# A change to a kernel

A Trainium2 kernel in Tile. Each change is traced through the code before it is run; then its result is given, and at the end why.

## The inputs

From the reference program:

~~~python
D_MODEL = 1024
BATCH = 1
SEQ = 256
DEPTH = 4
N_MIXERS = 3
MEM_LEN = 256
BLOCK = 128
ROPE_THETA = 10000.0
NEG = -1e30
LN_EPS = 1e-5
RMS_EPS = 1e-6
A_HEADS = 16
A_KV_HEADS = 4
A_HEAD_DIM = 64
A_WINDOW = 128
LRU_WIDTH = D_MODEL
LRU_BLOCKS = 4
LRU_BLOCK_W = LRU_WIDTH // LRU_BLOCKS
LRU_CONV = 4
LRU_C = 8.0
C_HEADS = 8
C_NOPE = 128
C_ROPE = 64
C_V = 128
C_Q_RANK = 384
C_KV_RANK = 256
X_HEADS = 4
X_HEAD_DIM = D_MODEL // X_HEADS
D_FF = 2816
FFN_CONV = 3
ALPHA = (2.0 * DEPTH) ** 0.25
BETA = (8.0 * DEPTH) ** -0.25
N_A = (DEPTH + 2) // 3
N_B = (DEPTH + 1) // 3
N_C = DEPTH // 3
DEPTH_2 = 1
PLE_DIM = 256
EPS = 1e-6
RET_HEADS = 4
RET_QK_DIM = 256
RET_V_DIM = 512
RET_CHUNK = 128
RET_ROPE_BASE = 10000.0
DIL_GROUPS = ((128, 1), (512, 4), (2048, 16))
DIL_SLOTS = 8
DIL_HEAD_DIM = 64
DIL_BLOCK = 128
ROPE_THETA_2 = 500000.0
ROPE_DIM = DIL_HEAD_DIM // 4
D_FF_2 = 4 * D_MODEL
RET_QK_W = RET_HEADS * RET_QK_DIM
RET_V_W = RET_HEADS * RET_V_DIM
def setup_inputs(seed=0):
    out = dict(first_inputs(seed))
    for name, value in second_inputs(seed + 1).items():
        if name != "x":
            out[name + "_2"] = value
    return out
def setup_inputs(seed=0):
    import zlib
    import numpy as np
    out = dict(_drawn_inputs(seed))
    spreads = {}
    factors = {'a_sinks': 4.031,
     'b_conv_b': 6.298,
     'b_b_rgate': 8.0,
     'b_b_igate': 8.0,
     'c_q_norm': 8.0,
     'c_kv_norm': 8.0,
     'f_conv_b': 8.0,
     'b_gate_2': 8.0,
     'g_post_mix_2': 4.082,
     'g_pre_mlp_2': 13.184,
     'g_post_mlp_2': 19.523,
     'g_pre_ple_2': 33.207,
     'b_ple_gate_2': 64.0,
     'g_post_ple_2': 25.633}
    for name, (base, spread) in spreads.items():
        noise = np.random.default_rng([zlib.crc32(name.encode()), seed]).standard_normal(out[name].shape)
        drawn = base * np.exp(spread * noise) if base else spread * noise
        out[name] = __import__('jax').numpy.asarray(drawn.astype(out[name].dtype))
    for name, factor in factors.items():
        out[name] = (out[name] * factor).astype(out[name].dtype)
    return out
~~~

## The kernel

This version passes the check below. Parts that the changes do not touch are left out, as marked.

~~~python
import math
from contextlib import ExitStack
import numpy as np
import concourse.bass as bass
import concourse.tile as tile
from concourse import mybir
from concourse.masks import make_identity
from concourse._compat import with_exitstack
F32 = mybir.dt.float32
F32R = mybir.dt.float32r
I32 = mybir.dt.int32
AF = mybir.ActivationFunctionType
ALU = mybir.AluOpType
AX = mybir.AxisListType.X
P = 128
D = 1024
T = 256
NT = 2
KD = D // P
DEPTH = 4
ALPHA = (2.0 * DEPTH) ** 0.25
LN_EPS = 1e-5
RMS_EPS = 1e-6
DFF = 2816
NFT = DFF // P
NEG = -1e30
GELU_A = 0.044715
GELU_S = math.sqrt(2.0 / math.pi)
TWO_PI = 2.0 * math.pi
def _parts(v, n, bits=12):
    out = []
    for _ in range(n):
        e = math.floor(math.log2(abs(v)))
        q = 2.0 ** (e - bits + 1)
        p = math.floor(v / q) * q
        out.append(p)
        v -= p
    return out
PI_PARTS = _parts(TWO_PI, 3)
PI_PARTS[2] = float(np.float32(TWO_PI - PI_PARTS[0] - PI_PARTS[1]))
LAG = 8
PIECE = 512
SPLIT = (2, 3)
SPLIT2 = (1, 1)
S_BUFS = {"e": 4, "q": 3, "p": 3, "pT": 4, "o": 1}
PS_BUFS = {"acc": 2, "po": 1, "tq": 1, "sc": 2, "tr": 2}
def col(n):
    return slice(n * 512, n * 512 + 512)
def tok(t):
    return slice(t * P, (t + 1) * P)
class Cols:
    def __init__(self, net, src, K, ncol):
        self.net, self.src, self.K, self.ncol = net, src, K, ncol
        self.kpu = 1024 // ncol
        self.kpr = 2 * self.kpu
        self.got, self.raws = {}, {}
    def load(self, k, pieces=1):
        net, ncol = self.net, self.ncol
        k0 = k // self.kpr * self.kpr
        if k0 not in self.raws:
            n = min(self.kpr, self.K - k0)
            r = self.raws[k0] = net.raw.tile([P, 2048], F32, tag="raw", name=net.nm("raw"))
            src = self.src(k0, n)
            dst = r[:, : n * ncol]
            if len(src.shape) == 3:
                dst, m = dst.rearrange("p (a n) -> p a n", a=n), n // pieces
                for x in range(0, n, m):
                    net.nc.sync.dma_start(dst[:, x : x + m], src[:, x : x + m])
            else:
                dst = dst.rearrange("p (a g n) -> p a g n", a=n, g=src.shape[2])
                for g in range(src.shape[2]):
                    net.nc.sync.dma_start(dst[:, :, g], src[:, :, g])
        return self.raws[k0], k0
    def get(self, k):
        if k not in self.got:
            net, ncol = self.net, self.ncol
            r, k0 = self.load(k)
# ... lines 78 to 86 left out
                    self.got[k0 + u + i] = (h[:, c], l[:, c])
        return self.got[k]
class Cat:
    def __init__(self, tiles):
        self.tiles = tiles
    def __getitem__(self, ix):
        a, k, b = ix
        return self.tiles[k // 4][a, k % 4, b]
class Skew:
    def __init__(self, depth=1):
        self.depth, self.todo = depth, []
    def unit(self, first, second):
        first()
        if len(self.todo) == self.depth:
            self.pop()
        self.todo.append([second])
    def then(self, f):
        self.todo[-1].append(f)
    def pop(self):
        for f in self.todo.pop(0):
            f()
    def flush(self):
        while self.todo:
            self.pop()
class Net:
    def __init__(self, ctx, tc, I, out, stop=None):
        self.ctx, self.tc, self.I, self.out, self.stop = ctx, tc, I, out, stop
        self.nc = tc.nc
        self.cnt = 0
        self.phase = "start"
    def nm(self, s):
        self.cnt += 1
        return f"{self.phase}.{s}_{self.cnt}"
    def pool(self, name, bufs, ctx=None, **kw):
        return (ctx or self.ctx).enter_context(self.tc.tile_pool(name=name, bufs=bufs, **kw))
    def s(self, tag, shape, dt=F32):
        return self.sp.tile([P] + list(shape), dt, tag=tag, name=self.nm(tag), bufs=S_BUFS[tag])
    def tiny(self, tag, shape):
        return self.tp.tile([P] + list(shape), F32, tag=tag, name=self.nm(tag))
    def wtile(self):
        return (self.wp.tile([P, 1024], F32R, tag="wh", name=self.nm("wh")),
                self.wp.tile([P, 1024], F32R, tag="wl", name=self.nm("wl")))
    def ps(self, tag, shape=(512,)):
        return self.pp.tile([P] + list(shape), F32, tag=tag, name=self.nm(tag), bufs=PS_BUFS[tag])
    def accs(self, t):
        return [self.ps("po"), self.ps("tq")] if t else [self.ps("acc"), self.ps("acc")]
    def vec(self, src, tag, pool=None):
        t = (pool or self.gb).tile([P, D], F32, tag=tag, name=self.nm("vec"))
        self.nc.sync.dma_start(t[:, : src.shape[0]], src.partition_broadcast(P))
        return t
    def split(self, src, hi, lo):
        self.nc.scalar.activation(hi, src, AF.Copy)
        self.nc.vector.tensor_sub(lo, src, hi.bitcast(F32))
    def cols(self, W, c0, ncol, K=KD):
        Wr = W.rearrange("(a p) n -> p a n", p=P)
        return Cols(self, lambda k0, n: Wr[:, k0 : k0 + n, c0 : c0 + ncol], K, ncol)
    def mm_nat(self, ps, Th, Tl, k, t, w, start, stop, csel=None):
        wh, wl = w
        if csel is not None:
            wh, wl = csel(wh), csel(wl)
        mm = self.nc.tensor.matmul
        mm(ps, Th[:, k, tok(t)], wh, start=start, stop=False)
        mm(ps, Th[:, k, tok(t)], wl, start=False, stop=False)
        mm(ps, Tl[:, k, tok(t)], wh, start=False, stop=stop)
    def mm_T(self, ps, w, cs, rh, rl, start, stop):
        wh, wl = w
        mm = self.nc.tensor.matmul
        mm(ps, wh[:, cs], rh, start=start, stop=False)
        mm(ps, wh[:, cs], rl, start=False, stop=False)
        mm(ps, wl[:, cs], rh, start=False, stop=stop)
    def proj_nat(self, ps, Th, Tl, t, cols, csel=None):
        for k in range(cols.K):
            self.mm_nat(ps, Th, Tl, k, t, cols.get(k), k == 0, k == cols.K - 1, csel)
    def proj_T(self, ps, cols, c0, Th, Tl):
        for k in range(cols.K):
            self.mm_T(ps, cols.get(k), slice(c0, c0 + P), Th[:, k, :], Tl[:, k, :], k == 0, k == cols.K - 1)
    def transp(self, src, n=4, tag="tr"):
        ps = self.ps(tag, (n, P))
        for j in range(n):
            self.nc.tensor.transpose(ps[:, j], src[:, j * P : (j + 1) * P], self.ident)
        return ps
    def T_split(self, src, hi, lo, n=4):
        self.split(self.transp(src, n), hi, lo)
    def rsqrt(self, v, n, eps):
        r = self.tiny("rs0", [1])
        self.nc.vector.tensor_scalar(r, v, 1.0 / n, eps, ALU.mult, ALU.add)
        o = self.tiny("rs1", [1])
        self.nc.gpsimd.tensor_tensor(o, r, self.mhalf, ALU.pow)
        return o
    def to_xT(self, t, n, src):
        sl = (slice(None), slice(4 * n, 4 * n + 4), tok(t))
        self.T_split(src, self.xTh[sl], self.xTl[sl])
    def new_xT(self):
        self.xTh = self.xp.tile([P, KD, T], F32R, tag="xTh", name=self.nm("xTh"))
        self.xTl = self.xp.tile([P, KD, T], F32R, tag="xTl", name=self.nm("xTl"))
    def new_oT(self):
        return (self.op.tile([P, KD, T], F32R, tag="oTh", name=self.nm("oTh")),
                self.op.tile([P, KD, T], F32R, tag="oTl", name=self.nm("oTl")))
    def ln(self, t, ps, g, b, xT=True):
        nc = self.nc
        x = self.x[t]
# ... lines 188 to 200 left out
    def steps(self, K, lag, split):
        def kn(t):
            m = K - split[t]
            return [(t, k, n) for k in range(m) for n in range(2)] + [(t, k, n) for n in range(2) for k in range(m, K)]
        a, b = kn(0), kn(1)
        out, i = a[: 2 * lag], 0
        for i in range(2 * K):
            out += a[2 * lag + i : 2 * lag + i + 1] + b[i : i + 1]
        return out
    def out_proj(self, cols, Th, Tl, tail, lag=LAG, split=SPLIT):
        K = cols.K
        acc, left = {}, [2 * K, 2 * K]
        for t, k, n in self.steps(K, min(lag, K), split):
            if t not in acc:
                acc[t] = self.accs(t)
            self.mm_nat(acc[t][n], Th, Tl, k, t, cols.get(k), k == 0, k == K - 1, lambda a: a[:, col(n)])
            left[t] -= 1
            if not left[t]:
                tail(t, acc[t])
    def ln_tail(self, i, j, xT=True):
        g = self.vec(self.I["ln_g"][i, j], "g")
        b = self.vec(self.I["ln_b"][i, j], "b")
        made = []
        def tail(t, ps):
            if not made and xT:
                self.new_xT()
                made.append(1)
            self.ln(t, ps, g, b, xT)
        return tail
    def setup(self):
        nc, I = self.nc, self.I
        self.const = self.pool("const", 1)
        self.raw = self.pool("raw", 3)
        self.wp = self.pool("w", 8)
        self.xp = self.pool("x", 1)
        self.gb = self.pool("gb", 1)
# ... lines 237 to 239 left out
        self.ident = self.const.tile([P, P], F32, name="ident")
        make_identity(nc, self.ident)
        self.mhalf = self.const.tile([P, 1], F32, name="mhalf")
        nc.vector.memset(self.mhalf, -0.5)
        self.x = [self.xp.tile([P, D], F32, tag=f"x{t}", name=f"x{t}") for t in range(NT)]
# ... lines 245 to 249 left out
        self.first.load(4)
        self.new_xT()
        self.x_xT(0)
    def x_xT(self, t):
        for n in range(2):
            self.to_xT(t, n, self.x[t][:, col(n)])
    def memkv(self, mp):
        nc, I = self.nc, self.I
        mT = [Cat([mp.tile([P, 4, T], F32R, tag=t, name=self.nm("memT")) for t in tags])
              for tags in (("kT", "mT1"), ("mT2", "mT3"))]
        for t in range(NT):
            for n in range(2):
                m = self.s("e", [512])
                nc.sync.dma_start(m, I["mem"][0, tok(t), col(n)])
                sl = (slice(None), slice(0, 4), tok(t))
                self.split(self.transp(m, 4, "tq"), mT[0].tiles[n][sl], mT[1].tiles[n][sl])
        self.memk = self.memp.tile([P, KD, T], F32, name="memk")
        self.memv = self.memp.tile([P, 2, D], F32, name="memv")
        W = I["mem_w_kv"]
        for p in range(4):
            w = self.cols(W, p * 256, 256)
            for j in range(2):
                ps = self.ps("acc", (T,))
                self.proj_T(ps, w, j * P, *mT)
                nc.scalar.activation(self.memk[:, 2 * p + j], ps, AF.Copy)
        for n in range(2):
            w = self.cols(W, D + n * 512, 512)
            for t in range(NT):
                ps = self.ps("acc")
                self.proj_nat(ps, *mT, t, w)
                nc.scalar.activation(self.memv[:, t, col(n)], ps, AF.Copy)
    def cross(self, i):
        nc, I = self.nc, self.I
        oTh, oTl = self.new_oT()
        ws = [self.cols(I["x_w_q"][i], n * 512, 512) for n in range(2)]
        sc = 256.0 ** -0.5
        def query(t, n):
            ps = self.ps("acc")
            self.proj_nat(ps, self.xTh, self.xTl, t, ws[n])
            q = self.s("e", [512])
            nc.scalar.activation(q, ps, AF.Copy)
            pt = self.transp(q, 4, "tq")
            qT = self.s("q", [4, P])
            nc.vector.tensor_copy(qT, pt)
            return qT
        def attn(t, n, qT):
            p = self.s("p", [2, T])
            def scores():
                pss = self.ps("sc", (2, T))
                for h in range(2):
                    for k in range(2):
                        nc.tensor.matmul(pss[:, h], qT[:, 2 * h + k], self.memk[:, 4 * n + 2 * h + k],
                                         start=k == 0, stop=k == 1)
                nm = self.tiny("nm", [2])
                nc.vector.tensor_reduce(nm, pss, AX, ALU.max)
                nc.vector.tensor_scalar_mul(nm, nm, -sc)
                sm = self.tiny("den", [2])
                for h in range(2):
                    nc.scalar.activation(p[:, h], pss[:, h], AF.Exp, bias=nm[:, h : h + 1], scale=sc,
                                         accum_out=sm[:, h : h + 1])
                rs = self.tiny("rd", [2])
                nc.vector.reciprocal(rs, sm)
                for h in range(2):
                    nc.vector.tensor_scalar_mul(p[:, h], p[:, h], rs[:, h : h + 1])
            def values():
                pT = self.s("pT", [2, 2, P])
                pt = self.transp(p.rearrange("p a n -> p (a n)"))
                nc.scalar.activation(pT.rearrange("p a b n -> p (a b) n"), pt, AF.Copy)
                po = self.ps("po", (4, P))
                for h in range(2):
                    for dt in range(2):
                        for m in range(2):
                            c = (2 * n + h) * 256 + dt * P
                            nc.tensor.matmul(po[:, 2 * h + dt], self.memv[:, m, c : c + P], pT[:, h, m],
                                             start=m == 0, stop=m == 1)
                sl = (slice(None), slice(4 * n, 4 * n + 4), tok(t))
                self.split(po, oTh[sl], oTl[sl])
            return scores, values
        sk = Skew()
        todo = [(t, n) for t in range(NT) for n in range(2)]
        qs = [query(*todo[0])]
        for x, tn in enumerate(todo):
            if x + 1 < len(todo):
                qs.append(query(*todo[x + 1]))
            sk.unit(*attn(*tn, qs[x]))
        sk.flush()
        self.phase += "o"
        self.out_proj(self.cols(I["x_w_o"][i], 0, D), oTh, oTl, self.ln_tail(i, 1))
    def ffn_cols(self, i):
        nc, I = self.nc, self.I
        rows = self.s("p", [4, P])
        for k in range(3):
            nc.sync.dma_start(rows[:44, k], I["f_conv_w"][i, k].rearrange("(f p) -> f p", p=P))
        nc.sync.dma_start(rows[:44, 3], I["f_conv_b"][i].rearrange("(f p) -> f p", p=P))
        ps = self.ps("tr", (4, 44))
        for k in range(4):
            nc.tensor.transpose(ps[:, k], rows[:44, k], self.ident[:44, :44])
        c = self.rp.tile([P, 4, 44], F32, tag="cols", name=self.nm("cols"))
        nc.vector.tensor_copy(c, ps)
        return c
    def nat_chunk(self, ws, t, dst, func=AF.Copy):
        out = []
        for w in ws:
            ps = self.ps("acc")
            self.proj_nat(ps, self.xTh, self.xTl, t, w)
            a = dst[:, len(out)]
            self.nc.scalar.activation(a, ps, func)
            out.append(a)
        return out
    def ffn(self, i, cc, pool):
        nc, I = self.nc, self.I
        W = I["f_w_up"][i]
        NPR = NFT // 2
        acc = {}
        def conv(ps, b, p):
            hc = self.s("e", [2, T])
            for j in range(2):
                f = b * NFT + 2 * p + j
                nc.scalar.activation(hc[:, j], ps[j], AF.Identity, bias=cc[:, 3, f : f + 1], scale=cc[:, 2, f : f + 1])
                for s in (1, 2):
                    nc.vector.scalar_tensor_tensor(hc[:, j, s:], ps[j][:, : T - s], cc[:, 2 - s, f : f + 1],
                                                   hc[:, j, s:], ALU.mult, ALU.add)
            return hc
        def glu(g, u):
            th = self.s("p", [2, T])
            nc.scalar.activation(th, g, AF.Tanh, scale=0.5)
            nc.vector.scalar_tensor_tensor(g, th, 1.0, g, ALU.add, ALU.mult)
            nc.vector.scalar_tensor_tensor(u, g, 0.5, u, ALU.mult, ALU.mult)
            hi, lo = self.s("q", [2, T], F32R), self.s("pT", [2, T], F32R)
            self.split(u, hi, lo)
            return hi, lo
        def up(p):
            gu = []
            for b in range(2):
                w = self.cols(W, b * DFF + p * 256, 256)
                pss = []
                for j in range(2):
                    ps = self.ps(("sc", "tr")[j], (T,))
                    self.proj_T(ps, w, j * P, self.xTh, self.xTl)
                    pss.append(ps)
                gu.append(conv(pss, b, p))
            return glu(*gu)
        def nat_up(nat, p):
            gu = []
            for b in range(2):
                ps = self.ps(("sc", "tr")[b], (2, T))
                for t in range(NT):
                    for j in range(2):
                        c = (2 * p + j) * P
                        nc.tensor.transpose(ps[:, j, tok(t)], nat[t][b][:, c : c + P], self.ident)
                gu.append(conv([ps[:, 0], ps[:, 1]], b, p))
            return glu(*gu)
        def down(p, w, hl, t):
            if p == 0:
                acc[t] = self.accs(t)
            for j in range(2):
                k = 2 * p + j
                for n in range(2):
                    self.mm_nat(acc[t][n], *hl, j, t, w.get(j), k == 0, k == NFT - 1, lambda a, n=n: a[:, col(n)])
        def wdown(p):
            return self.cols(I["f_w_down"][i, p * 256 : (p + 1) * 256], 0, D, 2)
        LAST = 3 if i < DEPTH - 1 else 4
        hl = {}
        def flush(p):
            if p < NPR - LAST:
                w = wdown(p)
                for t in range(NT):
                    down(p, w, hl[p], t)
        with self.tc.tile_pool(name=f"nat{i}", bufs=1) as np_:
            ws = [self.cols(W, b * DFF, 512) for b in range(2)]
            nat = [self.nat_chunk(ws, t, np_.tile([P, 2, 512], F32, name=self.nm("nat"))) for t in range(NT)]
# ... lines 421 to 428 left out
            def tail(t, ps):
                lnt(t, ps)
                if t == 0:
                    self.new_xT()
                self.pre_norm(t, g)
        flush(0)
        flush(2)
        for p in range(4, NPR):
            hl[p] = up(p)
            flush(1 if p == 4 else p - 2)
        flush(NPR - 2)
        flush(NPR - 1)
        self.down_end(acc, [wdown(p) for p in range(NPR - LAST, NPR)], [hl[p] for p in range(NPR - LAST, NPR)], tail)
    def down_end(self, acc, ws, hl, tail, split=SPLIT2):
        n_k = 2 * len(ws)
        left = [2 * n_k, 2 * n_k]
        for t, k, n in self.steps(n_k, n_k, split):
            self.mm_nat(acc[t][n], *hl[k // 2], k % 2, t, ws[k // 2].get(k % 2), False, k == n_k - 1,
                        lambda a: a[:, col(n)])
            left[t] -= 1
            if not left[t]:
                tail(t, acc[t])
    def rope(self, x, H, t, outs=None):
        nc = self.nc
        a, b = self.s("e", [H, 64]), self.s("e", [H, 64])
        C = self.ropeC[:, t, None, :].to_broadcast([P, H, 64])
# ... lines 455 to 464 left out
    def swa(self, j, mp):
        nc, I = self.nc, self.I
        W = I["a_w_qkv"][j]
        oTh, oTl = self.new_oT()
        sinks = mp.tile([P, 16], F32, tag="sinks", name=self.nm("sinks"))
        nc.sync.dma_start(sinks, I["a_sinks"][j].partition_broadcast(P))
        kT = mp.tile([P, 4, T], F32, tag="kT", name=self.nm("kT"))
        v = mp.tile([P, 2, 256], F32, tag="v", name=self.nm("v"))
        wkv = self.cols(W, 1024, 512) if j else self.first
        wq = [self.cols(W, n * 512, 512) for n in range(2)]
        def kv(t):
            ps = self.ps("acc")
            self.proj_nat(ps, self.xTh, self.xTl, t, wkv)
            nc.scalar.activation(v[:, t], ps[:, 256:512], AF.Copy)
            kd = self.s("q", [4, 2, 64])
            self.rope(ps[:, 0:256].rearrange("p (h d) -> p h d", d=64), 4, t, [kd[:, :, 0], kd[:, :, 1]])
            pt = self.transp(kd.rearrange("p a b d -> p (a b d)"), 4, "tq")
            nc.scalar.activation(kT[:, :, tok(t)], pt, AF.Copy)
        def q(t, c):
            ps = self.ps("acc")
            self.proj_nat(ps, self.xTh, self.xTl, t, wq[c])
            r = self.rope(ps.rearrange("p (h d) -> p h d", d=64), 8, t)
            qT = self.s("q", [4, P])
            nc.scalar.activation(qT, self.transp(r.rearrange("p h d -> p (h d)"), 4, "tq"), AF.Copy)
            return qT
        sk = Skew()
        def attn(t, c, qT):
            nk = (t + 1) * P
            nh = 512 // nk
            nkt = t + 1
            mask = self.mask[:, 256 - nk : 256]
            den = self.tiny("den", [4, 2])
            nm = self.tiny("nm", [4, 2])
            snk = sinks[:, 8 * c : 8 * c + 8].rearrange("p (a b) -> p a b", b=2)
            po = []
            def group(i0, par):
                r0 = 64 * par
                sm = self.s("p", [nh, nk])
                def scores():
                    ps = self.ps("sc", (nh, nk))
                    for x in range(nh):
                        g = (8 * c + 2 * (i0 + x)) // 4
                        nc.tensor.matmul(ps[:, x], qT[r0 : r0 + 64, i0 + x, :], kT[r0 : r0 + 64, g, :nk],
                                         start=True, stop=True)
                    nc.vector.scalar_tensor_tensor(sm, ps, 0.125, mask[:, None, :].to_broadcast([P, nh, nk]),
                                                   ALU.mult, ALU.add)
                    mx = self.tiny("mx", [nh])
                    nc.vector.tensor_reduce(mx, sm, AX, ALU.max)
                    nmx = nm[:, i0 : i0 + nh, par]
                    nc.vector.tensor_tensor(mx, mx, snk[:, i0 : i0 + nh, par], ALU.max)
                    nc.vector.tensor_scalar_mul(nmx, mx, -1.0)
                    for x in range(nh):
                        nc.scalar.activation(sm[:, x], sm[:, x], AF.Exp, bias=nm[:, i0 + x, par : par + 1],
                                             accum_out=den[:, i0 + x, par : par + 1])
                def values():
                    if not po:
                        po.append(self.ps("po", (8, 64)))
                    pT = self.s("pT", [nh, nkt, P])
                    pt = self.transp(sm.rearrange("p a n -> p (a n)"))
                    nc.scalar.activation(pT.rearrange("p a b n -> p (a b) n"), pt, AF.Copy)
                    for x in range(nh):
                        h = 2 * (i0 + x) + par
                        g = (8 * c + h) // 4
                        for kt in range(nkt):
                            nc.tensor.matmul(po[0][:, h], pT[:, x, kt], v[:, kt, g * 64 : g * 64 + 64],
                                             start=kt == 0, stop=kt == nkt - 1)
                return scores, values
            def finish():
                es = self.tiny("es", [4, 2])
                nc.vector.tensor_add(es, nm, snk)
                nc.scalar.activation(es, es, AF.Exp)
                nc.vector.tensor_add(den, den, es)
                rd = self.tiny("rd", [8])
                nc.vector.reciprocal(rd, den.rearrange("p a b -> p (a b)"))
                o = self.s("o", [8, 64])
                nc.vector.tensor_mul(o, po[0], rd[:, :, None].to_broadcast([P, 8, 64]))
                sl = (slice(None), slice(4 * c, 4 * c + 4), tok(t))
                self.T_split(o.rearrange("p h d -> p (h d)"), oTh[sl], oTl[sl])
            for i0 in range(0, 4, nh):
                for par in range(2):
                    sk.unit(*group(i0, par))
            sk.then(finish)
        kv(0)
        if j:
            q00 = q(0, 0)
            kv(1)
        else:
            self.x_xT(1)
            kv(1)
            q00 = q(0, 0)
        attn(0, 0, q00)
        q01 = q(0, 1)
        attn(0, 1, q01)
        q10 = q(1, 0)
        attn(1, 0, q10)
        q11 = q(1, 1)
        attn(1, 1, q11)
        sk.flush()
        return oTh, oTl
    def lru(self, j, mp):
        nc, I = self.nc, self.I
        rows = self.s("p", [P])
        vecs = [I["b_conv_w"][j, k] for k in range(4)] + [I[n][j] for n in ("b_conv_b", "b_b_rgate", "b_b_igate", "b_lambda")]
        for n, v in enumerate(vecs):
            nc.sync.dma_start(rows[8 * n : 8 * n + 8], v.rearrange("(f p) -> f p", p=P))
        psr = self.ps("tr", (64,))
        nc.tensor.transpose(psr, rows[:64], self.ident[:64, :64])
        cc = mp.tile([P, 8, 8], F32, name=self.nm("cc"))
        nc.vector.tensor_copy(cc.rearrange("p a b -> p (a b)"), psr)
        half = mp.tile([P, 2, 8], F32, name=self.nm("half"))
        nc.vector.tensor_scalar_mul(half, cc[:, 5:7], 0.5)
        lam = cc[:, 7]
        c4, e = mp.tile([P, 8], F32, name=self.nm("c4")), self.tiny("es", [8])
# ... lines 578 to 585 left out
        u = mp.tile([P, 8, T], F32, name=self.nm("u"))
        uh, ul = self.new_oT()
        W = I["b_w_in"][j]
        ws = [self.cols(W, D + n * 512, 512) for n in range(2)]
        nat = [self.nat_chunk(ws, t, mp.tile([P, 2, 512], F32, tag="am"[t], name=self.nm("nat"))) for t in range(NT)]
# ... lines 591 to 603 left out
        def gate_w(name):
            Wg = I[name][j].rearrange("h (a p) n -> p (h a) n", p=P)
            return Cols(self, lambda k0, n: Wg[:, k0 : k0 + n], 8, 256)
        wr, wi = gate_w("b_w_rgate"), gate_w("b_w_igate")
        am = {}
        def gates(hb):
            if hb % 2 == 0:
                am[hb // 2] = [mp.tile([P, 4, T], F32, tag=n, name=self.nm(n)) for n in "am"]
# ... lines 612 to 630 left out
        def scan(x):
            a, m = am[x]
            m2 = m.rearrange("p a n -> p (a n)")
            nc.scalar.activation(m2, m2, AF.Sqrt, scale=-1.0)
            for y in range(2):
                uf = u[:, 4 * x + 2 * y : 4 * x + 2 * y + 2]
                mf = m[:, 2 * y : 2 * y + 2]
                nc.vector.scalar_tensor_tensor(mf, uf, 0.5, mf, ALU.mult, ALU.mult)
                for z in range(2):
                    nc.vector.tensor_tensor_scan(uf[:, z], a[:, 2 * y + z], mf[:, z], 0.0, ALU.mult, ALU.add)
        def gelu(p):
            w = self.cols(W, p * 256, 256)
            ps = self.ps(("acc", "po", "acc", "tq")[p], (2, T))
            for q in range(2):
                self.proj_T(ps[:, q], w, q * P, self.xTh, self.xTl)
            g = self.s("e", [2, T])
            nc.scalar.activation(g, ps, AF.Square)
            nc.vector.scalar_tensor_tensor(g, g, 1.0 / GELU_A, ps, ALU.add, ALU.mult)
            nc.scalar.activation(g, g, AF.Tanh, scale=GELU_S * GELU_A)
            nc.vector.scalar_tensor_tensor(g, g, 1.0, ps, ALU.add, ALU.mult)
            return g
# ... lines 652 to 666 left out
    def mla(self, j, mp):
        nc, I = self.nc, self.I
# ... lines 669 to 671 left out
        cq = mp.tile([P, 2, 3, T], F32R, name=self.nm("cq"))
        ckv = mp.tile([P, 2, 2, T], F32R, name=self.nm("ckv"))
        krT = mp.tile([P, T], F32, name=self.nm("krT"))
# ... lines 675 to 689 left out
        v = self.xp.tile([P, 2, D], F32, tag="xTh", name=self.nm("v"))
# ... lines 691 to 693 left out
        def shared(hf):
            wq = self.cols(Wq, hf * 768, 768, 3)
            wkv = self.cols(Wkv, hf * 1024, 1024, 2)
            qrT = mp.tile([P, 2, 2, P], F32, tag="qrT", name=self.nm("qrT"), bufs=1)
# ... lines 698 to 708 left out
        def head(hl, wq, wkv):
            ps = self.ps("acc", (2, T))
            self.proj_T(ps[:, 0], wq, hl * 192, cq[:, 0], cq[:, 1])
            self.proj_T(ps[:, 1], wkv, hl * 256, ckv[:, 0], ckv[:, 1])
            qk = self.s("q", [2, T])
            nc.scalar.activation(qk, ps, AF.Copy)
            return qk
        def attn(h, qk, qrT):
            hl = h % 4
            r0 = 64 * (hl % 2)
            p = self.s("p", [384])
            def scores():
                pss = self.ps("sc", (384,))
                for t in range(NT):
                    o = pss[:, t * P : t * P + (t + 1) * P]
                    nk = (t + 1) * P
                    nc.tensor.matmul(o, qk[:, 0, tok(t)], qk[:, 1, :nk], start=True, stop=False)
                    nc.tensor.matmul(o, qrT[r0 : r0 + 64, t, hl // 2], krT[r0 : r0 + 64, :nk], start=False, stop=True)
                nc.vector.scalar_tensor_tensor(p, pss, sc, self.mask[:, 128:512], ALU.mult, ALU.add)
                nm, den, rd = (self.tiny(x, [2]) for x in ("nm", "den", "rd"))
                cs = [slice(t * P, t * P + (t + 1) * P) for t in range(NT)]
                for t in range(NT):
                    nc.vector.tensor_reduce(nm[:, t : t + 1], p[:, cs[t]], AX, ALU.max)
                nc.vector.tensor_scalar_mul(nm, nm, -1.0)
                for t in range(NT):
                    nc.scalar.activation(p[:, cs[t]], p[:, cs[t]], AF.Exp, bias=nm[:, t : t + 1],
                                         accum_out=den[:, t : t + 1])
                nc.vector.reciprocal(rd, den)
                for t in range(NT):
                    nc.vector.tensor_scalar_mul(p[:, cs[t]], p[:, cs[t]], rd[:, t : t + 1])
            def values():
                pT = self.s("pT", [3, P])
                nc.scalar.activation(pT, self.transp(p, 3), AF.Copy)
                pT2 = pT.rearrange("p a n -> p (a n)")
                po = self.ps("po", (T,))
                nc.tensor.matmul(po, v[:, 0, h * P : (h + 1) * P], pT2[:, 0:256], start=True, stop=False)
                nc.tensor.matmul(po[:, P:], v[:, 1, h * P : (h + 1) * P], pT2[:, 256:384], start=False, stop=True)
                self.split(po, oTh[:, h], oTl[:, h])
            return scores, values
        sk = Skew()
        ready = []
        for hf in range(2):
            wq, wkv, qrT = shared(hf)
            for hl in range(4):
                ready.append((4 * hf + hl, head(hl, wq, wkv), qrT))
                if len(ready) > 1:
                    sk.unit(*attn(*ready.pop(0)))
        sk.unit(*attn(*ready.pop(0)))
        sk.flush()
        return oTh, oTl
    def block1(self):
        I = self.I
        n = 0
        with ExitStack() as c2:
# ... lines 763 to 766 left out
            self.ropeC = cp.tile([P, 2, 64], F32, name="ropeC")
            self.ropeS = cp.tile([P, 2, 64], F32, name="ropeS")
            self.mask = cp.tile([P, 512], F32, name="mask")
            for t, nme in ((self.ropeC, "rope_c"), (self.ropeS, "rope_s"), (self.mask, "mask")):
                self.nc.sync.dma_start(t, I[nme])
            for i in range(DEPTH):
                kind, j = i % 3, i // 3
                self.phase = f"b{i}" + ("swa", "lru", "mla")[kind]
                with self.tc.tile_pool(name=f"m{i}", bufs=1) as mp:
                    oT = (self.swa, self.lru, self.mla)[kind](j, mp)
                    if i == 0:
                        self.phase = "memkv"
                        self.memkv(mp)
                self.phase = f"b{i}mo"
                W = I[("a_w_o", "b_w_o", "c_w_o")[kind]][j]
                self.out_proj(self.cols(W, 0, D), *oT, self.ln_tail(i, 0))
                n += 1
                if n == self.stop:
                    return True
                self.phase = f"b{i}x"
                cc = self.ffn_cols(i)
                self.cross(i)
                n += 1
                if n == self.stop:
                    return True
                if i == DEPTH - 1:
                    self.phase = "ang"
                    self.cp = self.pool("c2", 1, side="right")
                    self.angles()
                self.phase = f"b{i}f"
                with self.tc.tile_pool(name=f"pre{i}", bufs=1) as pool:
                    self.ffn(i, cc, pool)
                n += 1
                if n == self.stop:
                    return True
    def row_rsqrt(self, parts, n):
        ss = self.tiny("ss", [2])
        for i, a in enumerate(parts):
            junk = self.s("p", [512])
            self.nc.scalar.activation(junk, a, AF.Square, accum_out=ss[:, i : i + 1])
        v, o = self.tiny("rs0", [2]), self.tiny("rs1", [1])
        self.nc.vector.tensor_scalar(v[:, 0:1], ss[:, 0:1], 1.0 / n, RMS_EPS, ALU.mult, ALU.add)
        self.nc.vector.scalar_tensor_tensor(v[:, 1:2], ss[:, 1:2], 1.0 / n, v[:, 0:1], ALU.mult, ALU.add)
        self.nc.gpsimd.tensor_tensor(o, v[:, 1:2], self.mhalf, ALU.pow)
        return o
    def pre_norm(self, t, g):
        x = self.x[t]
        r = self.row_rsqrt([x[:, col(0)], x[:, col(1)]], D)
        for n in range(2):
            u = self.s("pT", [512])
            self.nc.vector.scalar_tensor_tensor(u, x[:, col(n)], r, g[:, col(n)], ALU.mult, ALU.mult)
            self.to_xT(t, n, u)
    def post_norm(self, t, ps, g):
        x = self.x[t]
        us = [self.s("pT", [512]) for _ in range(2)]
        r = self.row_rsqrt(ps, D)
        for n in range(2):
            self.nc.vector.tensor_mul(us[n], ps[n], g[:, col(n)])
        for n in range(2):
            self.nc.vector.scalar_tensor_tensor(x[:, col(n)], us[n], r, x[:, col(n)], ALU.mult, ALU.add)
    def norms_tail(self, post, pre):
        gp = self.vec(self.I[post][0], "g")
        gn = self.vec(self.I[pre][0], "b")
        made = []
        def tail(t, ps):
            if not made:
                self.new_xT()
                made.append(1)
            self.post_norm(t, ps, gp)
            self.pre_norm(t, gn)
        return tail
    def angles(self):
        nc, I = self.nc, self.I
        NA = T + 16
        pb = self.s("e", [T], I32)
        nc.sync.dma_start(pb, I["positions_2"][0].partition_broadcast(P))
        pc = self.cp.tile([P, 2], I32, name="posc")
        for t in range(NT):
            nc.sync.dma_start(pc[:, t : t + 1], I["positions_2"][0, tok(t)].unsqueeze(1))
        fr = self.cp.tile([P, 9], F32, name="freqs")
# ... lines 847 to 857 left out
        def nearest(o, a, m):
            nc.vector.tensor_scalar(o, a, 1.0 / TWO_PI, m, ALU.mult, ALU.add)
            nc.vector.tensor_scalar_add(o, o, -m)
        def less(k, part, a):
            nc.vector.scalar_tensor_tensor(r, k, -part, a, ALU.mult, ALU.add)
# ... lines 863 to 873 left out
        self.sin = self.cp.tile([P, NA], F32, name="sin")
        self.cos = self.cp.tile([P, NA], F32, name="cos")
        nc.scalar.activation(self.sin, r, AF.Sin)
        nc.scalar.activation(self.cos, ab, AF.Sin, bias=hp, scale=-1.0)
        self.dC = self.cp.tile([P, 2, 2, 8], F32, name="dC")
        self.dS = self.cp.tile([P, 2, 2, 8], F32, name="dS")
# ... lines 880 to 884 left out
    def b2(self, tag, shape):
        return self.bp.tile([P] + list(shape), F32, tag=tag, name=self.nm(tag))
    def o4(self, tag="o"):
        b = {"o": 2, "ya": 1}[tag]
        return (self.op.tile([P, 4, T], F32R, tag=tag + "h", name=self.nm(tag + "h"), bufs=b),
                self.op.tile([P, 4, T], F32R, tag=tag + "l", name=self.nm(tag + "l"), bufs=b))
    def dil_proj(self, sp):
        nc = self.nc
        W = self.I["w_in_2"][0]
        def cols(c0):
            Wr = W[:, c0 : c0 + 1536].rearrange("(a p) (g s n) -> p a g s n", p=P, g=3, s=4)
            return Cols(self, lambda k0, n: Wr[:, k0 : k0 + n, :, sp, :], KD, 384)
        kT, qT, v = self.b2("B", [3, T]), self.b2("C", [3, T]), self.b2("A", [2, 384])
# ... lines 898 to 914 left out
        for t in range(NT):
            ps = self.ps("acc", (384,))
            self.proj_nat(ps, self.xTh, self.xTl, t, wv)
            nc.scalar.activation(v[:, t], ps, AF.Copy)
        return qT, kT, v
    def dil_attn(self, sp, qkv, yh, yl, sk):
        nc = self.nc
        qT, kT, v = qkv
        def tile(t):
            nkt = t + 1
            nk = nkt * P
            parts = ((0, 1, 2),) if t == 0 else ((0, 1), (2,))
            den = self.tiny("den", [2, 2])
            po = []
            def slot(h):
                r0 = 64 * h
                sms = []
                def scores():
                    mxs = self.tiny("mx", [2])
                    for i, gs in enumerate(parts):
                        ps = self.ps("sc", (len(gs), nk))
                        for x, g in enumerate(gs):
                            nc.tensor.matmul(ps[:, x], qT[r0 : r0 + 64, g, tok(t)], kT[r0 : r0 + 64, g, :nk],
                                             start=True, stop=True)
                        sm = self.s("p", [len(gs), nk])
                        nc.vector.scalar_tensor_tensor(sm, ps, 0.125, self.dmask[:, gs[0] : gs[-1] + 1, T - nk :],
                                                       ALU.mult, ALU.add)
                        sms.append(sm.rearrange("p g n -> p (g n)"))
                        nc.vector.tensor_reduce(mxs[:, i : i + 1], sms[i], AX, ALU.max)
                    nm = self.tiny("nm", [1])
                    if t:
                        nc.vector.tensor_tensor(mxs[:, 0:1], mxs[:, 0:1], mxs[:, 1:2], ALU.max)
                    nc.vector.tensor_scalar_mul(nm, mxs[:, 0:1], -1.0)
                    for i in range(len(parts)):
                        nc.scalar.activation(sms[i], sms[i], AF.Exp, bias=nm, accum_out=den[:, h, i : i + 1])
                def values():
                    if not po:
                        po.append(self.ps("po", (2, 64)))
                    m = 0
                    for i, gs in enumerate(parts):
                        n = len(gs) * nkt
                        pT = self.s("pT", [n, P])
                        nc.scalar.activation(pT, self.transp(sms[i], n), AF.Copy)
                        for x in range(n):
                            g, kt = gs[x // nkt], x % nkt
                            nc.tensor.matmul(po[0][:, h], pT[:, x], v[:, kt, g * P + r0 : g * P + r0 + 64],
                                             start=m == 0, stop=m == 3 * nkt - 1)
                            m += 1
                return scores, values
            def finish():
                rd = self.tiny("rd", [2])
                if t:
                    nc.vector.tensor_add(den[:, :, 0], den[:, :, 0], den[:, :, 1])
                nc.vector.reciprocal(rd, den[:, :, 0])
                o = self.s("o", [2, 64])
                nc.vector.tensor_mul(o, po[0], rd[:, :, None].to_broadcast([P, 2, 64]))
                pt = self.transp(o.rearrange("p h d -> p (h d)"), 1)
                self.split(pt[:, 0], yh[:, sp, tok(t)], yl[:, sp, tok(t)])
            for h in range(2):
                sk.unit(*slot(h))
            sk.then(finish)
        for t in range(NT):
            tile(t)
    def gate_proj(self, c0, b, tag, ptag):
        nc = self.nc
        sg = [self.b2(tag, [D]) for _ in range(NT)]
        for n in range(2):
            w = self.cols(self.I["w_in_2"][0], c0 + n * 512, 512)
            bb = self.s("o", [512])
            nc.sync.dma_start(bb, b[col(n)].partition_broadcast(P))
            for t in range(NT):
                ps = self.ps(ptag)
                self.proj_nat(ps, self.xTh, self.xTl, t, w)
                o = sg[t][:, col(n)]
                nc.vector.tensor_add(o, ps, bb)
                nc.scalar.activation(o, o, AF.Tanh, scale=0.5)
        return sg
    def ret_proj(self, h):
        nc = self.nc
        W = self.I["w_in_2"][0]
        out = []
        for c0, tag in ((0, "C"), (1024, "D")):
# ... lines 997 to 1001 left out
            C = self.cos[:, None, :T].to_broadcast([P, 2, T])
            S = self.sin[:, :T]
# ... lines 1004 to 1023 left out
    def ret_attn(self, h, q, k, v, sg):
# ... lines 1025 to 1030 left out
        for x in range(2):
            nc.tensor.matmul(ps[:, 256:384], k[:, x, P:T], q[:, x, P:T], start=x == 0, stop=x == 1)
        st = self.s("pT", [384])
        nc.vector.tensor_mul(st, ps, dec)
        yh, yl = self.o4()
# ... lines 1036 to 1050 left out
        nc, I = self.nc, self.I
        ya = self.o4("ya")
        sk = Skew()
# ... lines 1054 to 1060 left out
        def ret_out(h, y, w, t):
            if h == 0:
                acc[t] = self.accs(t)
            for k in range(4):
                for n in range(2):
                    self.mm_nat(acc[t][n], *y, k, t, w.get(k), h == 0 and k == 0, h == 3 and k == 3,
                                lambda a, n=n: a[:, col(n)])
        self.phase = "rp0"
# ... lines 1069 to 1081 left out
        self.phase = "gr"
        sgr = self.gate_proj(10752, I["b_gate_2"][0, 0], "A", "sc")
        self.phase = "ro3"
# ... lines 1085 to 1089 left out
        self.phase = "ga"
        sga = self.gate_proj(11776, I["b_gate_2"][0, 1], "B", "sc")
        mT = [self.o4(), self.o4()]
        def mixed(t, ps):
            for n in range(2):
                g = sga[t][:, col(n)]
                nc.vector.scalar_tensor_tensor(g, g, 1.0, ps[n], ALU.add, ALU.mult)
                nc.vector.tensor_add(g, g, sgr[t][:, col(n)])
                pt = self.transp(g)
                hi, lo = mT[n][0][:, :, tok(t)], mT[n][1][:, :, tok(t)]
                nc.scalar.activation(hi, pt, AF.Copy, scale=0.5)
                nc.vector.scalar_tensor_tensor(lo, pt, 0.5, hi.bitcast(F32), ALU.mult, ALU.subtract)
        self.phase = "do"
        self.out_proj(self.cols(I["w_dil_out_2"][0], 0, D, 4), *ya, mixed)
        self.phase = "wo"
# ... lines 1105 to 1107 left out
        nc, I = self.nc, self.I
        pT = self.s("q", [2, T], F32R), self.s("pT", [2, T], F32R)
# ... lines 1110 to 1121 left out
    def mlp(self):
        nc, I = self.nc, self.I
        W = I["w_up_2"][0]
        acc = {}
        NPR = 16
        def up(p):
            w = self.cols(W, p * 256, 256)
            ps = self.ps(("sc", "tr")[p % 2], (2, T))
            for j in range(2):
                self.proj_T(ps[:, j], w, j * P, self.xTh, self.xTl)
            r, r2 = self.s("e", [2, T]), self.s("p", [2, T])
            nc.vector.tensor_scalar_max(r, ps, 0.0)
            nc.vector.tensor_mul(r2, r, r)
            hi, lo = self.s("q", [2, T], F32R), self.s("pT", [2, T], F32R)
            self.split(r2, hi, lo)
            return hi, lo
        def nat_up(nat, p):
            ps = self.ps(("sc", "tr")[p % 2], (2, T))
            for t in range(NT):
                for j in range(2):
                    c = (2 * (p % 2) + j) * P
                    nc.tensor.transpose(ps[:, j, tok(t)], nat[t][p // 2][:, c : c + P], self.ident)
            r2 = self.s("p", [2, T])
            nc.scalar.activation(r2, ps, AF.Square)
            hi, lo = self.s("q", [2, T], F32R), self.s("pT", [2, T], F32R)
            self.split(r2, hi, lo)
            return hi, lo
        def down(p, w, hl, t):
            if p == 0:
                acc[t] = self.accs(t)
            for j in range(2):
                for n in range(2):
                    self.mm_nat(acc[t][n], *hl, j, t, w.get(j), p == 0 and j == 0, p == NPR - 1 and j == 1,
                                lambda a, n=n: a[:, col(n)])
        def wdown(p):
            return self.cols(I["w_down_2"][0, p * 256 : (p + 1) * 256], 0, D, 2)
        LAST = 4
        hl = {}
        def flush(p):
            if p < NPR - LAST:
                w = wdown(p)
                for t in range(NT):
                    down(p, w, hl[p], t)
# ... lines 1165 to 1182 left out
        nc, I = self.nc, self.I
        ws = [self.cols(I["w_ple_gate_2"][0], n * 512, 512) for n in range(2)]
        gp = self.vec(I["g_post_ple_2"][0], "g")
        bb = self.vec(I["b_ple_gate_2"][0], "b")
# ... lines 1187 to 1207 left out
    def block2(self):
        with ExitStack() as c2:
            self.bp = self.pool("b", 2, c2)
            self.op = self.pool("o2", 1, c2)
            self.dmask = self.cp.tile([P, 3, T], F32, name="dmask")
# ... lines 1213 to 1222 left out
    def finish(self):
        for t in range(NT):
            self.nc.sync.dma_start(self.out[0, tok(t), :], self.x[t])
@with_exitstack
def kernel_body(ctx: ExitStack, tc: tile.TileContext, I, out, stop=None):
    net = Net(ctx, tc, I, out, stop)
    net.setup()
    if net.block1():
        net.finish()
    else:
        net.block2()
def _consts():
# ... lines 1235 to 1237 left out
    def nat(a):
        return np.ascontiguousarray(a.reshape(2, P, -1).transpose(1, 0, 2)).astype(np.float32)
# ... lines 1240 to 1253 left out
    return {
        "dil_mask": np.stack(dil, 1).astype(f32),
        "decay": dec.astype(f32),
        "freqs": np.concatenate([rinv[:, None], np.tile(dfr[None, :], (P, 1))], 1).astype(f32),
# ... lines 1258 to 1261 left out
_INS = [
# ... lines 1263 to 1269 left out
def kernel(**inputs):
# ... lines 1271 to 1276 left out
    for name, a in given.items():
        arrays[f"in_{name}_dram"] = a
        args[name] = nc.dram_tensor(f"in_{name}_dram", a.shape, mybir.dt.from_np(a.dtype), kind="ExternalInput").ap()
    out = nc.dram_tensor("out_0_dram", (1, T, D), F32, kind="ExternalOutput").ap()
# ... lines 1281 to 1285 left out
~~~

## The check

Each version is built for the chip and then run in the instruction-level simulator with its race detector on. The run must end, and the outputs must be finite and agree with the reference within bounds. A version can fail by a data race, a semaphore race, a deadlock, NaN or inf, wrong values, a read of memory that it has not written, or a refusal by the build. The simulator fills memory that was never written with NaN and refuses most reads of bytes that still belong to an earlier tile. Tile gives a tile its slot at its first write; tiles of one tag take their slots in the order in which the code first writes them, while other ready work may be reordered; a deadlock over slots is found when the kernel is built.

## Change 1, to the kernel above

~~~diff
--- before.py
+++ after.py
@@ -1,4 +1,5 @@
 import math
+from itertools import islice
 from contextlib import ExitStack
 import numpy as np
 import concourse.bass as bass
@@ -39,10 +40,12 @@
 PI_PARTS = _parts(TWO_PI, 3)
 PI_PARTS[2] = float(np.float32(TWO_PI - PI_PARTS[0] - PI_PARTS[1]))
 LAG = 8
+SWA_AHEAD = True
+FILL0 = 1
 PIECE = 512
 SPLIT = (2, 3)
 SPLIT2 = (1, 1)
-S_BUFS = {"e": 4, "q": 3, "p": 3, "pT": 4, "o": 1}
+S_BUFS = {"e": 4, "q": 3, "p": 3, "pT": 4}
 PS_BUFS = {"acc": 2, "po": 1, "tq": 1, "sc": 2, "tr": 2}
 def col(n):
     return slice(n * 512, n * 512 + 512)
@@ -93,18 +96,22 @@
         a, k, b = ix
         return self.tiles[k // 4][a, k % 4, b]
 class Skew:
-    def __init__(self, depth=1):
-        self.depth, self.todo = depth, []
+    def __init__(self, fill=()):
+        self.todo, self.fill = [], iter(fill)
     def unit(self, first, second):
         first()
-        if len(self.todo) == self.depth:
-            self.pop()
+        next(self.fill, None)
+        self.flush()
         self.todo.append([second])
     def then(self, f):
         self.todo[-1].append(f)
     def pop(self):
         for f in self.todo.pop(0):
             f()
+    def rest(self):
+        self.flush()
+        for _ in self.fill:
+            pass
     def flush(self):
         while self.todo:
             self.pop()
@@ -256,13 +263,14 @@
     def memkv(self, mp):
         nc, I = self.nc, self.I
         mT = [Cat([mp.tile([P, 4, T], F32R, tag=t, name=self.nm("memT")) for t in tags])
-              for tags in (("kT", "mT1"), ("mT2", "mT3"))]
+              for tags in (("mT0", "mT1"), ("mT2", "mT3"))]
         for t in range(NT):
             for n in range(2):
                 m = self.s("e", [512])
                 nc.sync.dma_start(m, I["mem"][0, tok(t), col(n)])
                 sl = (slice(None), slice(0, 4), tok(t))
                 self.split(self.transp(m, 4, "tq"), mT[0].tiles[n][sl], mT[1].tiles[n][sl])
+            yield
         self.memk = self.memp.tile([P, KD, T], F32, name="memk")
         self.memv = self.memp.tile([P, 2, D], F32, name="memv")
         W = I["mem_w_kv"]
@@ -272,12 +280,14 @@
                 ps = self.ps("acc", (T,))
                 self.proj_T(ps, w, j * P, *mT)
                 nc.scalar.activation(self.memk[:, 2 * p + j], ps, AF.Copy)
+            yield
         for n in range(2):
             w = self.cols(W, D + n * 512, 512)
             for t in range(NT):
                 ps = self.ps("acc")
                 self.proj_nat(ps, *mT, t, w)
                 nc.scalar.activation(self.memv[:, t, col(n)], ps, AF.Copy)
+                yield
     def cross(self, i):
         nc, I = self.nc, self.I
         oTh, oTl = self.new_oT()
@@ -487,7 +497,7 @@
             qT = self.s("q", [4, P])
             nc.scalar.activation(qT, self.transp(r.rearrange("p h d -> p (h d)"), 4, "tq"), AF.Copy)
             return qT
-        sk = Skew()
+        sk, fill = Skew(), iter(() if j else self.memkv(mp))
         def attn(t, c, qT):
             nk = (t + 1) * P
             nh = 512 // nk
@@ -536,7 +546,7 @@
                 nc.vector.tensor_add(den, den, es)
                 rd = self.tiny("rd", [8])
                 nc.vector.reciprocal(rd, den.rearrange("p a b -> p (a b)"))
-                o = self.s("o", [8, 64])
+                o = self.s("q", [8, 64])
                 nc.vector.tensor_mul(o, po[0], rd[:, :, None].to_broadcast([P, 8, 64]))
                 sl = (slice(None), slice(4 * c, 4 * c + 4), tok(t))
                 self.T_split(o.rearrange("p h d -> p (h d)"), oTh[sl], oTl[sl])
@@ -546,20 +556,24 @@
             sk.then(finish)
         kv(0)
         if j:
-            q00 = q(0, 0)
-            kv(1)
+            qT = q(0, 0)
+            order = ((0, 0), (0, 1), (1, 0), (1, 1))
         else:
             self.x_xT(1)
-            kv(1)
-            q00 = q(0, 0)
-        attn(0, 0, q00)
-        q01 = q(0, 1)
-        attn(0, 1, q01)
-        q10 = q(1, 0)
-        attn(1, 0, q10)
-        q11 = q(1, 1)
-        attn(1, 1, q11)
-        sk.flush()
+            order = ((0, 0), (1, 0), (0, 1), (1, 1))
+        kv(1)
+        if not j:
+            qT = q(0, 0)
+        for n, tc in enumerate(order):
+            qn = q(*order[n + 1]) if n < 3 and SWA_AHEAD else None
+            if n == FILL0:
+                sk.fill = islice(fill, 2)
+            if n == 3:
+                sk.fill = fill
+            attn(*tc, qT)
+            if n < 3:
+                qT = qn or q(*order[n + 1])
+        sk.rest()
         return oTh, oTl
     def lru(self, j, mp):
         nc, I = self.nc, self.I
@@ -774,9 +788,6 @@
                 self.phase = f"b{i}" + ("swa", "lru", "mla")[kind]
                 with self.tc.tile_pool(name=f"m{i}", bufs=1) as mp:
                     oT = (self.swa, self.lru, self.mla)[kind](j, mp)
-                    if i == 0:
-                        self.phase = "memkv"
-                        self.memkv(mp)
                 self.phase = f"b{i}mo"
                 W = I[("a_w_o", "b_w_o", "c_w_o")[kind]][j]
                 self.out_proj(self.cols(W, 0, D), *oT, self.ln_tail(i, 0))
@@ -966,7 +977,7 @@
                 if t:
                     nc.vector.tensor_add(den[:, :, 0], den[:, :, 0], den[:, :, 1])
                 nc.vector.reciprocal(rd, den[:, :, 0])
-                o = self.s("o", [2, 64])
+                o = self.s("q", [2, 64])
                 nc.vector.tensor_mul(o, po[0], rd[:, :, None].to_broadcast([P, 2, 64]))
                 pt = self.transp(o.rearrange("p h d -> p (h d)"), 1)
                 self.split(pt[:, 0], yh[:, sp, tok(t)], yl[:, sp, tok(t)])
@@ -980,7 +991,7 @@
         sg = [self.b2(tag, [D]) for _ in range(NT)]
         for n in range(2):
             w = self.cols(self.I["w_in_2"][0], c0 + n * 512, 512)
-            bb = self.s("o", [512])
+            bb = self.s("e", [512])
             nc.sync.dma_start(bb, b[col(n)].partition_broadcast(P))
             for t in range(NT):
                 ps = self.ps(ptag)
~~~

### Trace

1. The diff, hunk by hunk.
   - Imports `islice`.
   - Adds `SWA_AHEAD`, `FILL0`; drops tag "o" from `S_BUFS`.
   - `Skew`: depth removed, `fill` iterator added, `unit` advances the fill and then flushes; `rest` added.
   - `memkv`: first tag "kT" becomes "mT0"; becomes a generator with yields.
   - `swa`: builds `fill`; `o` moves to tag "q"; the order of q/attn calls is looped; `sk.rest()`.
   - `block1`: direct `memkv` call removed.
   - `dil_attn`: `o` moves to tag "q". `gate_proj`: `bb` moves to tag "e".

2. `Skew` equivalence. Old depth 1: `first()`, pop if one entry is queued, append. New: `first()`, `next(fill)`, `flush()` pops the at most one entry, append. With an empty fill the order is the same. Is `Skew(depth)` called with an argument somewhere? The printed calls are all `Skew()`; mixer2's shows `sk = Skew()`. Does any remaining line use `self.s("o", ...)`, which would raise KeyError on `S_BUFS["o"]`? Printed users were swa, dil_attn and gate_proj, all changed. `o4` uses `self.op` with tag "o", a different pool and dictionary. Left-out lines (ple, ret_attn) cannot be seen.

3. Generator consumption. `fill = iter(self.memkv(mp))` for j=0 (block 0), an empty tuple for block 3. Yields: 2 (per t), 4 (per p), 4 (n, t): 10. Units per attn: t=0 has nk=128, nh=4, one i0, two par: 2 units. t=1 has nk=256, nh=2: 4 units. Order for j=0: (0,0) 2 units, (1,0) 4, (0,1) 2, (1,1) 4.
   - n=0: the fill is `iter(())`, so nothing.
   - n=1: `islice(fill, 2)`; units 1 and 2 take two yields (memT t=0, t=1); units 3 and 4 find islice exhausted without consuming more.
   - n=2: exhausted islice, nothing.
   - n=3: `sk.fill = fill`; 4 units take yields 3..6, the four memk parts.
   - `rest`: flush, then `for _ in self.fill` drains yields 7..10 and the end.
   So memk and memv are both fully written before `mp` closes. For j=1 fill is empty and `sk.rest()` only flushes. `islice(fill,2)` on an empty iterator yields nothing.

4. Name `tc` in `for n, tc in enumerate(order)`: local to `swa`; `self.tc` is separate. `qT = qn or q(...)`: is the truth of a tile object safe? With `SWA_AHEAD` True, `qn` is a tile for n<3; if a tile defined `__len__` or `__bool__` oddly this could misfire. A tile of shape [P,4,P] has nonzero length under an ordinary `__len__`, and a plain object is true. Were it false, q would merely be recomputed. `attn` closures take qT as an argument, so no late binding.

5. Tag "q" slots, 3. Users in swa: `kd`, each `qT`, now `o`. Trace j=0 in write order: kd0, kd1, q00, then n=0 `qn=q(1,0)`, attn(0,0).
   - attn(0,0): unit A scores; unit B scores; pop A values; B queued with finish(0,0).
   - n=1: `qn=q(0,1)` is written: live q: q00 (last read by B's scores, already issued), q10, q01. This takes the third slot after kd0, kd1, q00, q10, so q01 takes kd1's slot: sequence kd0 s0, kd1 s1, q00 s2, q10 s0, q01 s1.
   - attn(1,0): unit 1 scores (reads q10), fill, flush: B values, finish writes o into s2 (q00). q00's readers, A and B scores, are earlier in code. Good.
   - n=2: if the slots go round, qn=q11 gets s0 (q10). q10's readers: attn(1,0)'s four score groups, all issued before. Good.
   - attn(0,1): unit 1 scores with q01, then flush: last values and finish(1,0) writes o in s1? Order is o, q11, then this o: with three slots it rotates to q01's slot s1 if the slots go round robin, and q01's second unit's scores come later in the code. Does this deadlock? Slots need not rotate: allocation is from a free pool. Live at that point: q01 (second unit to come), q11, and the previous o (finish(0,0)) in s2, read by T_split transposes already issued. With q11 in s0 the free slot is s2, so live q's are q01, q11 and new o: 3 of 3.

6. Step 5's rotation question, followed further. Does the pool release by availability or by strict rotation? The language describes allocation of "slots from free pool", with releases depending on all accessors. Under the pool view a slot is the first one released: o(0,0) is released after its four transposes, needing nothing of q01. The new o needs po values and den, no later tile. So no cycle.
   The same count elsewhere:
   - n=3, attn(1,1): first unit's flush writes o(0,1): live q11 and at most one dead tile.
   - j=1, order (0,0),(0,1),(1,0),(1,1): before attn(0,1) the live ones are q01 and q10; o(0,0) is third. Before attn(1,0): q10, q11, and o(0,1). Before attn(1,1): q11, o(1,0).
   Never more than 3 live tiles. The maximum holds while only one qn is ahead.

7. memkv interleaved: tags. `self.s("e")` 4 slots: rope's a, b are two "e" tiles, used and returned (r, transposed at once). m is one "e". No held "e" across. `transp(m,4,"tq")`: "tq" 1 bank; q's and kv's transposes use it and evacuate at once. "acc" 2: q's ps, memkv's ps; evacuated at once. `po`: held over group values of one attn tile; memkv does not touch it. In attn(1,0)'s first unit the fill runs before B's values, holding nothing.
   "raw" 3 and "w" 8: `wq` Cols cache `got` tiles. wq[0] first got in q(0,0), reused in q(1,0); wq[1] in q(0,1), q(1,1). In the j=0 order q00, q10, q01, q11 run, with q11 called at n=2, before memk loads begin at n=3. ncol=512: kpu 2, K=8, four wtile units: 4 of 8 "w" slots per Cols. wkv(first) 4, wq[0] 4, wq[1] 4: wq[1] takes first's slots, whose readers were issued by kv(1). Memk weights begin after q11, so wq is finished. The first two yields use no weights. No Cols is revisited after eviction. For memv, w is used for t=0 then t=1 with yields between, and during `rest` no other weights load.
   `ncol=256` for memk: kpu 4, two units per Cols, consumed in one step.

8. The "p" tag, 3 slots: sm per group: queued one plus current one; memkv uses none. "pT" 4: one per values. "tiny" tags: den, nm allocated per attn; finish of the previous attn runs after the next attn's den tile is created. `tiny`'s bufs are left out (lines 237–239), but den(prev) live with den(next) existed before in Skew. With `tr` 2: T_split in finish evacuates at once.

9. Space. "o" removed frees 512*4=2 KiB; "mT0" adds P×4×256 F32R, 4 KiB, in `mp` of block 0, where kT, v, sinks, mT1..3 also live: 4+2+0.06+16 KiB. Other pools m1, m2 hold more (lru: u 8 KiB, am 4×... 8 or 16, cc), so m0 at 22 KiB is below lru's: u 8 + a, m 4 KiB each at bufs 1 = 16 printed, plus left-out ones; mla: cq 6 + ckv 4 + krT 1 + qrT 2. The m0 peak may therefore rise by a net 2 KiB over before. The coexisting block-1 pools (memp, rp, o, const, raw 24, w 64, x: xTh/xTl 16 + x 8, gb 8, e 8, q 6, p 6, pT 8, oT 16) total roughly 160–180 KiB with memk/memv 16 included, under 208 though left-out tiles prevent a sum. The `nat`/`pre` stage of ffn is also partly left out.

10. `mT0` is separate from kT now because kT is still read while memT is live: attn(1,0) onward reads kT after the first fill. mT tiles are first written in order (t=0,n=0: mT0 via tiles[0], mT2; n=1: mT1, mT3). All are written before memk reads: both yields precede. `mem` DMA reads input only. memk/memv are read in `cross` after `swa` returned. stop paths are unaffected.

11. `gate_proj` bb in "e", 4 slots: held over two projections; the gate_proj itself uses no other "e". dil_attn `o` in "q": the ret/dil interleaving is partly left out; o is transient, read by one transpose, and dil's qT is in `b2("C")`. Long-lived "q" holders in ret_proj/mixer2 are not visible.

12. Weighing. No printed fault was met. The riskiest new access is finish's `o` in the three "q" slots while two qT tiles are alive; it is closed by the earlier `o`'s transposes being issued first. The remaining risk is space in m0 and the left-out mixer2 lines. The forecast is a pass.

Verdict before the run: it passes the check (chance of passing: 80 in 100).

### Result

The version passed the check.

## Why change 1 passed

A near version deadlocked:

~~~text
DeadlockException: Deadlock detected!
Tile b0swa.wh_92_495 (needed by I-497, InstActivation from kernel.py::142) is waiting for a slot of tag 'wh' of pool 'w' (bufs=8); all of that tag's slots are held by b0swa.wh_34_260, b0swa.wh_36_266, b0swa.wh_39_286, b0swa.wh_41_292, b0swa.wh_72_410, b0swa.wh_74_416, b0swa.wh_77_436, b0swa.wh_79_442.
Tile b0swa.raw_143_832 (needed by I-833, InstDMACopy from kernel.py::68) is waiting for a slot of tag 'raw' of pool 'raw' (bufs=3); all of that tag's slots are held by b0swa.raw_107_600, b0swa.raw_127_729, b0swa.raw_91_493.
[cut]
~~~

From that version to this one:

~~~diff
--- before.py
+++ after.py
@@ -1,3 +1,4 @@
 import math
+from itertools import islice
 from contextlib import ExitStack
 import numpy as np
@@ -40,4 +41,6 @@
 PI_PARTS[2] = float(np.float32(TWO_PI - PI_PARTS[0] - PI_PARTS[1]))
 LAG = 8
+SWA_AHEAD = True
+FILL0 = 1
 PIECE = 512
 SPLIT = (2, 3)
@@ -495,5 +498,5 @@
             nc.scalar.activation(qT, self.transp(r.rearrange("p h d -> p (h d)"), 4, "tq"), AF.Copy)
             return qT
-        sk = Skew(() if j else self.memkv(mp))
+        sk, fill = Skew(), iter(() if j else self.memkv(mp))
         def attn(t, c, qT):
             nk = (t + 1) * P
@@ -554,17 +557,21 @@
         kv(0)
         if j:
-            q00 = q(0, 0)
-            kv(1)
+            qT = q(0, 0)
+            order = ((0, 0), (0, 1), (1, 0), (1, 1))
         else:
             self.x_xT(1)
-            kv(1)
-            q00 = q(0, 0)
-        attn(0, 0, q00)
-        q01 = q(0, 1)
-        attn(0, 1, q01)
-        q10 = q(1, 0)
-        attn(1, 0, q10)
-        q11 = q(1, 1)
-        attn(1, 1, q11)
+            order = ((0, 0), (1, 0), (0, 1), (1, 1))
+        kv(1)
+        if not j:
+            qT = q(0, 0)
+        for n, tc in enumerate(order):
+            qn = q(*order[n + 1]) if n < 3 and SWA_AHEAD else None
+            if n == FILL0:
+                sk.fill = islice(fill, 2)
+            if n == 3:
+                sk.fill = fill
+            attn(*tc, qT)
+            if n < 3:
+                qT = qn or q(*order[n + 1])
         sk.rest()
         return oTh, oTl
~~~

The easiest place to break is tag 'wh' of pool 'w', which has 8 slots. For ncol=512, `self.kpu = 1024 // ncol` is 2, so eight k use four wh tiles. `wq[0]` and `wq[1]` together fill all 8, and `got` keeps them until q(1,0) and q(1,1) have read them.

The near version gave `Skew` the generator at once. The two units of attn(0,0) took the two memT yields, and the first unit of attn(0,1) started memk's weights before q(1,0). The message fits: wh_92 waits while two groups of four (34 to 41 and 72 to 79, likely `wq[0]` and `wq[1]`) hold every slot. q(1,0) cannot run ahead, since its "acc" tile comes after memk's and tiles of one tag are first written in code order. The waiting raw tile is likely a consequence.

Here `sk.fill = islice(fill, 2)` at n=1 allows only the two weight-free yields. q11 is made at n=2, and `if n == 3: sk.fill = fill` releases memk only then, so every reader of `wq` is ahead of it in the code. The rule comes from the message and the stated tag order.

On a chip. No chip run of this version is shown, and a pass in the simulator leaves that open.

The trace in hindsight. Step 7 decided it: "q11 called at n=2, before memk loads begin at n=3", with 4+4 slots for `wq`. Step 12 instead ranked the three "q" slots as riskiest; the near version's run shows that tag 'wh' was the tight one.

Step 9 is not supported where it says "m0 at 22 KiB is below lru's": the printed lru tiles come to about 16.3 KiB and mla's to 13, and the rest is left out. Its list sums to 180 KiB without m0, about 202 with it; the build settles the space.

Step 6 rested on reading allocation as a free pool; the pass settles that no deadlock arises there. The left-out mixer2 and ple lines, open in steps 2 and 11, also gave no failure.

To carry over. When weight-loading work is interleaved into earlier code, count the weight-tile slots still held by cached columns that have a later reader in the code, and, where these and the new tiles together exceed the tag's bufs, check that the new loads start after that last reader.
